# A change to a kernel

A Trainium2 kernel in raw Bass. Each change is traced through the code before it is run; then its result is given, and at the end why.

## The inputs

From the reference program:

~~~python
D_MODEL = 1024
BATCH = 1
SEQ = 512
DEPTH = 1
HEAD_DIM = 64
BRANCH_W = D_MODEL // 4
N_BRANCH = 4
N_HEADS = BRANCH_W // HEAD_DIM
SC_K = 3
SB_BLOCK = 128
SSM_GROUPS = 2
SSM_STATE = 64
SSM_CONV_K = 4
SSM_CHUNK = 256
SSM_CONV_DIM = BRANCH_W + 2 * SSM_GROUPS * SSM_STATE
MOBA_BLOCK = 256
MOBA_TOPK = 3
MOBA_QCHUNK = 128
SEQ_MULTIPLE = 256
FFN_HIDDEN = ((8 * D_MODEL + 3 * 256 - 1) // (3 * 256)) * 256
RMS_EPS = 1e-6
W_A_IN = 3 * BRANCH_W
W_B_IN = 3 * BRANCH_W
W_C_IN = BRANCH_W + SSM_CONV_DIM + N_HEADS
W_D_IN = 3 * BRANCH_W
W_G_IN = N_BRANCH * D_MODEL
IN_SPLITS = [W_A_IN, W_A_IN + W_B_IN, W_A_IN + W_B_IN + W_C_IN,
             W_A_IN + W_B_IN + W_C_IN + W_D_IN]
N_IN = W_A_IN + W_B_IN + W_C_IN + W_D_IN + W_G_IN
CHUNK = 64
EPS = 1e-6
ATT_HEADS = 16
ATT_KV_HEADS = 2
ATT_GROUP = ATT_HEADS // ATT_KV_HEADS
ATT_WIDTH = ATT_HEADS * HEAD_DIM
KV_WIDTH = ATT_KV_HEADS * HEAD_DIM
WINDOW = 128
WINDOW_CHUNKS = WINDOW // CHUNK
ROPE_THETA = 500000.0
def setup_inputs(seed=0):
    out = dict(first_inputs(seed))
    for name, value in second_inputs(seed + 1).items():
        if name != "x":
            out[name + "_2"] = value
    return out
def setup_inputs(seed=0):
    import zlib
    import numpy as np
    out = dict(_drawn_inputs(seed))
    spreads = {}
    factors = {'ssm_conv_b': 4.486,
     'ssm_norm_g': 6.155,
     'norm2_g': 4.616,
     'final_g': 2.75,
     'norm_g_2': 3.039,
     'b_merge_2': 24.563,
     'att_sinks_2': 64.0,
     'sg_b_2': 2.889,
     'sg_ln_g_2': 8.0,
     'sg_ln_b_2': 28.96}
    for name, (base, spread) in spreads.items():
        noise = np.random.default_rng([zlib.crc32(name.encode()), seed]).standard_normal(out[name].shape)
        drawn = base * np.exp(spread * noise) if base else spread * noise
        out[name] = __import__('jax').numpy.asarray(drawn.astype(out[name].dtype))
    for name, factor in factors.items():
        out[name] = (out[name] * factor).astype(out[name].dtype)
    return out
~~~

## The kernel

This version passes the check below. Parts that the changes do not touch are left out, as marked.

~~~python
import numpy as np
import concourse.bass as bass
from concourse import mybir
from contextlib import ExitStack
from dataclasses import dataclass
SEQ, DM = 512, 1024
P = 128
KD = DM // P
TT = SEQ // P
HEADS, DH = 4, 64
BW = HEADS * DH
FFN = 2816
# ... lines 13 to 16 left out
UC = 256
HALF = SEQ // 2
KB = 1024
IN_XA, IN_BG, IN_CG = 0, BW, 2 * BW
# ... lines 21 to 43 left out
class Seven:
# ... lines 45 to 47 left out
    T0: int
    base: int
    kt: int
    kind: str
    i: int
# ... lines 53 to 59 stand in the diff
    AX = mybir.AxisListType
    EXP_LN, EXP_TANH = "natural_log_exp_and_others", "exp_and_others"
    ctx = ExitStack()
    with ctx:
        base = (nc.sbuf_base + 31) // 32 * 32
        def place(name, shape, kb, dt=f32):
            return nc.alloc_sbuf_tensor_at(name, shape, dt, offset=base + int(kb * KB))
        sems = {}
        def sem(name):
            if name not in sems:
                sems[name] = ctx.enter_context(nc.semaphore(name))
            return sems[name]
        raw = place("raw", [P, 2, 8, UC], 0)
        whi = place("whi", [P, 2, 8, UC], 16, f32r)
        wlo = place("wlo", [P, 2, 8, UC], 32, f32r)
# ... lines 75 to 77 left out
        xT = place("xT", [P, KD, SEQ], 60)
        hh = place("hh", [P, KD, SEQ], 76, f32r)
        hl = place("hl", [P, KD, SEQ], 92, f32r)
        c1 = place("c1", [P, 640], 108)
        ones_r = place("ones_r", [P, P], 110.5, f32r)
        prm = place("prm", [P, NPAR], 112)
# ... lines 84 to 90 stand in the diff
        merged = place("merged", [P, KD, SEQ], Z0)
        yh = [place(f"yh{i}", [P, 2, SEQ], Z0 + 16 + 8 * i, f32r) for i in range(2)]
        yl = [place(f"yl{i}", [P, 2, SEQ], Z0 + 20 + 8 * i, f32r) for i in range(2)]
        U0 = Z0 + 32
        mh = place("mh", [P, KD, SEQ], U0, f32r)
        ml = place("ml", [P, KD, SEQ], U0 + 16, f32r)
# ... lines 97 to 105 left out
        ks = place("ks", [P, 2, SEQ], U0 + 12)
        bmx = place("bmx", [P, SEQ], Z0 + 8)
        cmx = place("cmx", [P, SEQ], Z0 + 10)
        ydh = place("ydh", [P, 2, SEQ], U0, f32r)
        ydl = place("ydl", [P, 2, SEQ], U0 + 4, f32r)
        qb = place("qb", [P, 2, SEQ], Z0 + 64)
        kb = place("kb", [P, 2, SEQ], Z0 + 68)
        vb = place("vb", [P, TT, BW], Z0 + 72)
        T0 = Z0 + 76
# ... lines 115 to 121 stand in the diff
        stsp = place("stsp", [P, 1280], T0 + 9)
        mp = place("mp", [P, 1280], T0 + 4)
        mpt = place("mpt", [P, 1280], T0 + 9)
        stp = place("stp", [P, 1280], U0 + 16)
        msq = place("msq", [P, 2, SEQ], Z0 + 28)
        msqh = place("msqh", [P, 2, SEQ], U0 + 28, f32r)
# ... lines 128 to 195 left out
        blk_b = [place(f"blk_b{i}", [P, 2, 512], Z0 + at) for i, at in enumerate((64, 68, 90, 94))]
        q_hi = place("q_hi", [P, 4, 512], Z0, f32r)
        x_hi = [place(f"x_hi{i}", [P, 4, 512], Z0 + at, f32r) for i, at in enumerate((84, 72))]
# ... lines 199 to 204 stand in the diff
        ident = c1[:, 0:128]
        u_incl = c1[:, 128:256]
# ... lines 207 to 216 stand in the diff
        dts = sml[:, 40:56]
        dts2 = sml[:, 56:72]
        dtq = sml[:, 72:88]
        adt = sml[:, 88:104]
        adt_past = sml[:, 40:52]
        acs = sml[:, 104:120]
        ealog = sml[:, 120:124]
# ... lines 224 to 235 left out
        lrs = sml[:, 228:232]
        row_sq = sml[:, 172:180].rearrange("p (t h) -> p t h", h=2)
        row_b = sml[:, 180:184]
        row_sq2 = sml[:, 184:186]
        half_c = sml[:, 232:252]
        G = [ctx.enter_context(nc.psum_tensor(f"gemm{i}", [P, 512], f32)) for i in range(4)]
# ... lines 242 to 248 stand in the diff
        w_score = mix01[:, :].rearrange("p (h e c) -> p h e c", h=2, e=2)
        def w_min(v):
# ... lines 251 to 259 left out
        def as_f32(ap):
            return ap.bitcast(f32)
# ... lines 262 to 270 left out
        def cols(w, c0, n, k0=0, k=KD):
            return w[k0 * P:(k0 + k) * P, bass.ds(c0, n)].rearrange("(k p) c -> p k c", p=P)
# ... lines 273 to 283 left out
        for part in FFN_PARTS:
# ... lines 285 to 303 left out
        def group(kind, n0, count, kt=4):
# ... lines 305 to 325 left out
        def blocks(t, slot, b, count=1):
# ... lines 327 to 344 left out
        Y, X, Z, W = 0, 1, 2, 3
# ... lines 346 to 386 left out
        K_GROUPS = (slice(0, 2), slice(2, 4))
        def later(ks):
            return slice(4 + ks.start, 4 + ks.stop)
        def raw_count(n):
            def dmas(m):
                return 2 if N_VV <= m < N_VV + 2 or n_b0 <= m < n_c0 or n_d0 <= m <= n_e0 else 1
            return 16 * sum(dmas(m) for m in range(n % 2, n + 1, 2))
# ... lines 394 to 402 stand in the diff
                if n >= 2:
# ... lines 404 to 420 stand in the diff
                    if c is None:
                        for i, cv in enumerate((IN_VD, IN_VB)):
                            load(n, cols(w_in, cv, UC, 4 * (n - N_VV), 4), raw[:, n % 2, i::2, :])
                    else:
                        load(n, cols(w_in, c, UC))
                if n == 7:
                    sp.wait_ge(sem("ya"), 2)
                    sp.wait_ge(sem("silu"), 4)
                    for half, whole in ((bmx, bm), (cmx, cm)):
# ... lines 430 to 436 stand in the diff
                    for j in range(2):
                        u, slot = 2 * i + j, (n0 + j) % 2
# ... lines 439 to 441 left out
                        sp.wait_ge(sem("lo_done"), 2 * u + 2 * (n0 - 1))
# ... lines 443 to 469 left out
            sp.wait_ge(sem("tile_done"), tiles_before(n_c0))
            for f, (n0, part, h0) in enumerate(ffn_units):
# ... lines 472 to 489 left out
                sp.wait_ge(sem("tile_done"), tiles_before(n0 + part))
                sp.dma_start(cs2[:, :, :], cst2a.rearrange("p (a s) -> p a s", a=2)).then_inc(sem("c2_in"), 16)
                sp.dma_start(lng[:, :], ln_g.partition_broadcast(P)).then_inc(sem("c2_in"), 16)
                stream(n0 + part + 2, 2, down_from(2 * UC))
                sp.wait_ge(sem("tile_free"), tiles_before(n0 + part))
                sp.dma_start(lnb[:, :], ln_b.partition_broadcast(P)).then_inc(sem("c2_in"), 16)
                sp.dma_start(bsb[:, :, :].rearrange("p g i -> p (g i)"), sg_b.partition_broadcast(P)).then_inc(sem("c2_in"), 16)
# ... lines 497 to 499 left out
            sp.wait_ge(sem("tile_done"), tiles_before(n_e0))
# ... lines 501 to 507 left out
                        sp.wait_ge(sem("lo_done"), 4 * p + 2 * (n0 + j - 1))
# ... lines 509 to 552 left out
            sp.wait_ge(sem("tile_done"), T_END)
# ... lines 554 to 558 left out
            for t, h, done, count in ((2, 0, "out_dve", 1), (2, 1, "out_act", 1), (3, 0, "out_dve", 2), (3, 1, "out_act", 2),
                                      (0, 0, "row_pre", 15), (0, 1, "out_dve", 3), (1, 0, "out_act", 3), (1, 1, "out_dve", 4)):
                sp.wait_ge(sem(done), count)
# ... lines 562 to 564 left out
        def _(pool):
            def rest(n, s, with_b=False):
                pool.wait_ge(sem("hi_done"), n + 1)
# ... lines 568 to 570 left out
                for j in range(2):
                    for k in (0, 4):
                        a = lambda t: t[:, s, k:k + 4, j * P:(j + 1) * P]
                        last = nc.gpsimd.tensor_tensor(a(wlo), a(raw), as_f32(a(whi)), ALU.subtract)
                    last.then_inc(sem("lo_done"), 1)
            def rests(n0, n1, with_b=False):
                if (n1 - n0) // 2:
                    with pool.Fori(0, (n1 - n0) // 2) as i:
                        for s in range(2):
# ... lines 580 to 594 stand in the diff
            sub, mult = ALU.subtract, ALU.mult
            def plain_rest(u, b, f, k):
                return nc.gpsimd.tensor_tensor(part_of(wlo, u, b), raw_block(u, f, k), as_f32(part_of(whi, u, b)), sub)
            def first_rests(u):
                pool.wait_ge(sem("s_hi"), 5 * u.w + 1)
                plain_rest(u, A11, 0, 0)
                plain_rest(u, A12, 0, 1).then_inc(sem("lo_done"), 1)
            def fourth_rest(u):
                pool.wait_ge(sem("hi_done"), u.n + 1)
                pool.wait_ge(sem("s_made"), 3 * u.w + 3)
                plain_rest(u, A22, 1, 1).then_inc(sem("lo_done"), 1)
# ... lines 606 to 680 left out
            for t, h, count in ((1, 0, 2), (0, 0, 2), (2, 1, 4), (3, 1, 6)):
                pool.wait_ge(sem("row_sq"), count)
# ... lines 683 to 687 left out
            tt(o, o, rcol[:, 0:1].broadcast_to((P, 512)), mult).then_inc(sem("row_pre"), 1)
# ... lines 689 to 706 left out
        def _(pe):
            mm = nc.tensor.matmul
            def gemm_fm(T, n, s, xh, xl, kts, col, first, whi_=whi, wlo_=wlo, hooks=None, ready=None):
                bank = bank_of(T) if isinstance(T, int) else G[T[1]]
# ... lines 711 to 718 stand in the diff
                    if ready:
                        pe.wait_ge(sem(ready[0]), ready[1] + k + 1)
                    w = whi_[:, s, k, col:col + P]
                    mm(bank[:, :], w, xh[:, k, :], start=(k == 0), stop=False)
                    mm(bank[:, :], w, xl[:, k, :], start=False, stop=False)
                    if hooks and 2 * k + 2 in hooks:
                        hooks[2 * k + 2]()
                if whi_ is whi:
                    pe.wait_ge(sem("lo_done"), 2 * n + 1 + col // P)
                for k in range(kts):
                    last = mm(bank[:, :], wlo_[:, s, k, col:col + P], xh[:, k, :], start=False, stop=(k == kts - 1))
                    if hooks and 2 * kts + k + 1 in hooks:
                        hooks[2 * kts + k + 1]()
                last.then_inc(sem("tile_done"), 1)
            def wide_unit(n, half, T0, hook):
                s = n % 2
                for t in range(TT):
                    o, tok = bank_of(T0 + t)[:, :], slice(t * P, (t + 1) * P)
                    if half == 0:
                        pe.wait_ge(sem("tile_free"), free_before(T0 + t))
                    if t == 0:
                        pe.wait_ge(sem("hi_done"), n + 1)
# ... lines 741 to 744 left out
                    if t == 0:
                        pe.wait_ge(sem("lo_done"), 2 * n + 2)
# ... lines 747 to 749 left out
                    if half == 1:
                        last.then_inc(sem("tile_done"), 1)
# ... lines 752 to 760 left out
            def unit_last_k(n, xh, xl, kts, ready, between=None, between_at=0, hooks=None):
                last_k, s = kts - 1, n % 2
                tiles = [(bank_of(tiles_before(n) + j), j * P) for j in range(2)]
                for j, (bank, col) in enumerate(tiles):
                    pe.wait_ge(sem("tile_free"), free_before(tiles_before(n) + j))
                    if j == 0:
                        pe.wait_ge(sem("hi_done"), n + 1)
# ... lines 768 to 775 left out
                    pe.wait_ge(sem("lo_done"), 2 * n + 1 + j)
# ... lines 777 to 781 left out
                for bank, col in tiles:
                    w = whi[:, s, last_k, col:col + P]
# ... lines 784 to 824 stand in the diff
                    o = M[0][32 * (k % 4):32 * (k % 4) + 32, :]
                    last = mm(o, wdt[:, k, :], xT[:, k, :], start=(k < 4), stop=(k >= 4), tile_position=(0, 32 * (k % 4)))
# ... lines 827 to 841 left out
            def st_acs():
# ... lines 843 to 845 left out
                mm(M[3][:, HEADS:TT * HEADS], ones, adt_past, start=False, stop=True).then_inc(sem("acs_ps"), 1)
# ... lines 847 to 875 left out
            def st_mn(g):
                if g:
                    pe.wait_ge(sem("yrstd"), g)
                else:
                    pe.wait_ge(sem("warm"), 2)
                pe.wait_ge(sem("ysq_lo"), g + 1)
                mm(M[1][:, :], ones_r[:, :], msqh[:, g, :], start=True, stop=False)
                mm(M[1][:, :], ones_r[:, :], msql[:, g, :], start=False, stop=True).then_inc(sem("ysum_ps"), 1)
# ... lines 884 to 946 left out
            stages = {"dt": st_dt, "dtT": st_dtT, "xsT": st_xsT, "acs": st_acs, "cb": st_cb, "mh1": st_mh1, "mh2": st_mh2,
                      "mn": st_mn, "mo1": st_mo1, "mo2": st_mo2, "mo3": st_mo3, "st1": st_st1, "st2": st_st2,
# ... lines 949 to 967 stand in the diff
                n = n_b0 + i
                s = n % 2
# ... lines 970 to 980 left out
            def seven_products(u, x, ready):
# ... lines 982 to 984 left out
                def product(o, b, xi, lo_ready=None):
# ... lines 986 to 991 left out
                    if lo_ready:
                        pe.wait_ge(sem("lo_done"), lo_ready)
# ... lines 994 to 1006 left out
                product(bank(u, X)[:, x_a12], A12, 1).then_inc(sem("part_ps"), 1)
# ... lines 1008 to 1011 left out
                pe.wait_ge(sem("hi_done"), n + 1)
                product(bank(u, W)[:, w_a22], A22, 6, 2 * n + 2).then_inc(sem("part_ps"), 1)
                pe.wait_ge(sem("s_lo"), 3 * w + 2)
                product(bank(u, X)[:, x_s2], S2, 4).then_inc(sem("part_ps"), 1)
                pe.wait_ge(sem("s3_lo"), w + 1)
                product(bank(u, Z)[:, right], S3, 5).then_inc(sem("tile_done"), 1)
                pe.wait_ge(sem("s_lo"), 3 * w + 3)
                product(bank(u, W)[:, w_s4], S4, 2).then_inc(sem("tile_done"), 1)
# ... lines 1020 to 1030 left out
                        pe.wait_ge(sem("warm"), 2)
# ... lines 1032 to 1051 left out
                last.then_inc(sem("r_ps"), 1)
# ... lines 1053 to 1057 left out
                last.then_inc(sem("r_ps"), 1)
# ... lines 1059 to 1094 left out
                    pe.wait_ge(sem("w_o"), m)
# ... lines 1096 to 1113 left out
            for p in range(4):
                n = n_qz + 2 * p
                for u in range(2):
                    for j in range(2):
                        gemm_fm(tiles_before(n + u) + j, n + u, (n + u) % 2, hh, hl, KD, j * P, j == 0,
                                hooks={at: w_slot for at in W_AT[2 * u + j]} if p else {4: (sum_both, turn_rows)[j]} if u == 0 else None)
# ... lines 1120 to 1134 left out
            made = {A11: ("t_lo", 8), A12: ("t_lo", 9), S1: ("t_lo", 5), A22: ("t_lo", 10), S2: ("t_lo", 6), S3: ("t_lo", 7),
# ... lines 1136 to 1215 left out
        def _(act):
            fn = nc.scalar.activation
            def split(n, i=0):
                if n >= N_UNITS:
                    return
                act.wait_ge(sem(f"raw_in{n % 2}"), 32 * i + raw_count(n))
                if n in FIRST_HALF:
                    act.wait_ge(sem("half_done"), FIRST_HALF.index(n) + 1)
                elif n >= 2:
                    act.wait_ge(sem("tile_done"), 4 * i + tiles_before(n - 1))
                s = n % 2
                a = lambda t: t[:, s].rearrange("p k c -> p (k c)")
                if n_b0 <= n < n_c0:
                    fn(a(whi_b), a(raw_b), ACT.Copy)
                fn(a(whi), a(raw), ACT.Copy).then_inc(sem("hi_done"), 1)
            links = [0]
            def link(ins):
                links[0] += 1
                ins.then_inc(sem("act_link"), 1)
                act.wait_ge(sem("act_link"), links[0])
            def rsqrt(dst, mean_of, n):
                link(fn(dst, mean_of, ACT.Ln, scale=1.0 / n, bias=pcol("eps", 0)))
# ... lines 1238 to 1267 stand in the diff
                fn(dta, dta, ACT.Exp, scale=-1.0).then_inc(sem("dt_exp"), 1)
            def st_cb(g):
# ... lines 1270 to 1275 left out
            def st_mh1(h):
                act.wait_ge(sem("seg"), h + 1)
                fn(dec[:, :], dec[:, :], ACT.Exp).then_inc(sem("decay"), 1)
            def st_mn(g):
                act.wait_ge(sem("ysum_ps"), g + 1)
                act.preload_act_table_set(EXP_LN)
                rsqrt(mrs[:, g, :], M[1][:, :], P).then_inc(sem("yrstd"), 1)
# ... lines 1283 to 1310 left out
            def st_st1(h):
# ... lines 1312 to 1321 left out
                fn(stl[:, :], stl[:, :], ACT.Exp, scale=-1.0).then_inc(sem("st_act"), 1)
# ... lines 1323 to 1326 left out
                fn(stl[:, :], stl[:, :], ACT.Exp).then_inc(sem("st_act"), 1)
# ... lines 1328 to 1341 left out
            def st_mh2(h):
                if h % 2:
                    act.wait_ge(sem("y_mid"), h // 2 + 1)
                    fn(msqh[:, h // 2, :], sz[:, h // 2, :], ACT.Square).then_inc(sem("y_sq"), 1)
                    fn(msq[:, h // 2, :], sz[:, h // 2, :], ACT.Square).then_inc(sem("y_sq"), 1)
# ... lines 1347 to 1353 stand in the diff
                        if i >= 1:
                            act.wait_ge(sem("silu"), i)
# ... lines 1356 to 1367 left out
            for i in range(N_B):
                n = n_b0 + i
                for j in range(2):
# ... lines 1371 to 1375 left out
                    if i // 4 == 3:
                        m = t - 24
                        act.wait_ge(sem("m_sum"), m + 1)
                        fn(mh[:, m, :], merged[:, m, :], ACT.Copy, scale=0.5).then_inc(sem("m_hi"), 1)
                    run_mix(stages, 24 + t)
            for p in range(4):
                for j in range(2):
# ... lines 1383 to 1388 left out
                    fn(hh[:, m, :], xT[:, m, :], ACT.Copy, scale=pcol("g2", m)).then_inc(sem("h_hi"), 1)
                    fn(SQ0[m % 2][:, :], xT[:, m, :], ACT.Square).then_inc(sem("sq12"), 1)
                    fn(hn[:, m, :], xT[:, m, :], ACT.Copy, scale=pcol("g2", m)).then_inc(sem("hn"), 1)
# ... lines 1392 to 1394 left out
            rsqrt(R[:, :], M[0][:, :], DM).then_inc(sem("R2"), 1)
            def t_his():
                for i, made in ((0, 1), (1, 2), (3, 3), (2, 4)):
                    act.wait_ge(sem("t_made"), made)
                    fn(t_hi[:, i], t_sum[i][:, :, :], ACT.Copy).then_inc(sem("t_hi"), 1)
            def first_his(u):
                act.wait_ge(sem(f"raw_in{u.n % 2}"), raw_count(u.n))
                if u.first:
                    act.wait_ge(sem("tile_done"), tiles_before(u.n - 1))
# ... lines 1404 to 1411 left out
            def fourth_hi(u):
                if not u.first:
                    act.wait_ge(sem("part_ps"), 5 * u.w - 1)
                fn(part_of(whi, u, A22), raw_block(u, 1, 1), ACT.Copy).then_inc(sem("hi_done"), 1)
# ... lines 1416 to 1424 left out
                        act.wait_ge(sem("tile_done"), u.T)
# ... lines 1426 to 1430 left out
                    act.wait_ge(sem("tile_done"), u.T if u.first else u.T - 1)
# ... lines 1432 to 1434 left out
                    act.wait_ge(sem("tile_done"), u.T)
# ... lines 1436 to 1447 left out
                fn(whi[:, n % 2], raw[:, n % 2], ACT.Copy).then_inc(sem("hi_done"), 1)
# ... lines 1449 to 1512 left out
                    fn(hh[:, m, :], xT[:, m, :], ACT.Copy, scale=fgng[:, m:m + 1]).then_inc(sem("h_hi"), 1)
# ... lines 1514 to 1557 left out
                act.wait_ge(sem("w_o"), m + 1)
# ... lines 1559 to 1604 left out
                act.wait_ge(sem("tile_done"), T + 1)
# ... lines 1606 to 1661 left out
            def sum_highs(g):
                ks = K_GROUPS[g]
# ... lines 1664 to 1670 left out
            squares = [0]
# ... lines 1672 to 1709 left out
            act.wait_ge(sem("tile_done"), T_END - 2)
# ... lines 1711 to 1750 left out
            act.wait_ge(sem("row_sq"), squares[0])
            link(fn(rcol[:, 1:2], row_sq2[:, 1:2], ACT.Ln, scale=1.0 / DM, bias=row_b[:, 1:2]))
            fn(rcol[:, 1:2], rcol[:, 1:2], ACT.Exp, scale=-0.5).then_inc(sem("R2"), 1)
            row_out(1, 0, 5, 11)
        @block.vector
        def _(dve):
            v = nc.vector
            tt, ts, stt = v.tensor_tensor, v.tensor_scalar, v.scalar_tensor_tensor
            links = [0]
            def link(ins):
                links[0] += 1
                ins.then_inc(sem("dve_link"), 1)
                dve.wait_ge(sem("dve_link"), links[0])
            def tile_ready(T):
                dve.wait_ge(sem("tile_done"), T + 1)
# ... lines 1766 to 1773 left out
            def scaled_tm(T, dsts, w):
                tile_ready(T)
                for i, (t, dst) in enumerate(dsts):
# ... lines 1777 to 1796 stand in the diff
            dve.wait_ge(sem("wdt_in"), 16)
            tt(wdt[:, :, 0:HEADS], wdt_in[:, :, :], pcol("g1", 0, KD).unsqueeze(2).broadcast_to((P, KD, HEADS)), ALU.mult)\
# ... lines 1799 to 1806 left out
            def silu_out(i, dst, val):
                dve.wait_ge(sem("sig"), i + 1)
                stt(out=dst, in0=etmp[:, :], scalar=1.0, in1=val, op0=ALU.add, op1=ALU.mult).then_inc(sem("silu"), 1)
# ... lines 1810 to 1818 left out
            def st_dt():
                dve.wait_ge(sem("dt_ps"), 1)
                tt(dtf[:, :], M[0][:, :], R[:, :], ALU.mult).then_inc(sem("dt_f"), 1)
            def st_dtT():
# ... lines 1823 to 1825 left out
                tt(by_head, by_head, pcol("dtb", 0, 4).unsqueeze(1).broadcast_to((P, TT, HEADS)), ALU.add).then_inc(sem("dt_f"), 1)
# ... lines 1827 to 1835 left out
                for d in (15, 13, 11, 9, 7, 5, 3):
                    link(stt(out=dtq, in0=dtq, scalar=1.0 / d, in1=dts2, op0=ALU.add, op1=ALU.mult))
# ... lines 1838 to 1844 stand in the diff
                link(v.tensor_copy(adt_past[:, 0:HEADS], adt[:, 0:HEADS]))
                for m in range(1, TT - 1):
# ... lines 1847 to 1893 left out
            def st_ml(g):
                dve.wait_ge(sem("y_sq"), 2 * g + 2)
                tt(msql[:, g, :], msq[:, g, :], as_f32(msqh[:, g, :]), ALU.subtract).then_inc(sem("ysq_lo"), 1)
            def st_mn(g):
# ... lines 1898 to 1901 left out
                tt(yl[1][:, g, :], sz[:, g, :], as_f32(yh[1][:, g, :]), ALU.subtract).then_inc(sem("yc_lo"), 1)
# ... lines 1903 to 1956 left out
            def st_st3(h):
                out_lo("yb_hi", yh[0], yl[0], "yb_lo", h)
# ... lines 1959 to 1964 stand in the diff
                    if n == 0:
# ... lines 1966 to 1971 stand in the diff
                            for f in range(2):
                                conv_a(f)
                            for f in range(2):
                                dve.wait_ge(sem("ya_hi"), f + 1)
                                tt(yl[0][:, f, :], xa[:, f, :], as_f32(yh[0][:, f, :]), ALU.subtract).then_inc(sem("ya_lo"), 1)
# ... lines 1977 to 1994 left out
            for i in range(N_B):
                n, br = n_b0 + i, i // 4
                for j in range(2):
# ... lines 1998 to 2000 left out
                    tt(g, G[T % 4][:, :], R[:, :], ALU.mult).then_inc(sem("tile_free"), 1)
# ... lines 2002 to 2020 left out
            def accumulate(acc, sq, m, count):
                if m == 0:
                    v.tensor_copy(acc[:, :], sq[0][:, :]).then_inc(sem("acc"), 1)
                else:
                    dve.wait_ge(sem("acc"), count)
                    tt(acc[:, :], acc[:, :], sq[m % 2][:, :], ALU.add).then_inc(sem("acc"), 1)
            def add_residual(T, m):
                tile_ready(T)
                tt(xT[:, m, :], xT[:, m, :], G[T % 4][:, :], ALU.add).then_inc(sem("tile_free"), 1)
            for m in range(KD):
                add_residual(tiles_before(n_c0) + m, m)
                dve.wait_ge(sem("h_hi"), KD + m + 1)
                stt(out=hl[:, m, :], in0=xT[:, m, :], scalar=pcol("g2", m), in1=as_f32(hh[:, m, :]),
                    op0=ALU.mult, op1=ALU.subtract).then_inc(sem("h_lo"), 1)
# ... lines 2035 to 2122 left out
                    dve.wait_ge(sem("tile_done"), u.T + 1)
# ... lines 2124 to 2134 left out
                dve.wait_ge(sem("tile_done"), u.T + 2)
# ... lines 2136 to 2140 left out
            for f, (n0, part, h0) in enumerate(ffn_units):
# ... lines 2142 to 2153 left out
                T0 = tiles_before(n0 + part)
# ... lines 2155 to 2183 left out
                    dve.wait_ge(sem("h_hi"), 2 * KD + m + 1)
                    stt(out=hl[:, m, :], in0=xT[:, m, :], scalar=fgng[:, m:m + 1], in1=as_f32(hh[:, m, :]),
                        op0=ALU.mult, op1=ALU.subtract).then_inc(sem("h_lo"), 1)
# ... lines 2187 to 2214 left out
            dve.wait_ge(sem("r_ps"), 2)
# ... lines 2216 to 2229 left out
                dve.wait_ge(sem("r_ps"), 3)
# ... lines 2231 to 2256 left out
                tt(att_t[:, :], M[3][:, :], za_tile(m), ALU.mult).then_inc(sem("w_o"), 1)
# ... lines 2258 to 2297 left out
                        dve.wait_ge(sem("w_o"), m - 3)
# ... lines 2299 to 2441 left out
            def late_sums(g):
                ks = K_GROUPS[g]
# ... lines 2444 to 2447 left out
            def late_rests(g):
                ks = K_GROUPS[g]
# ... lines 2450 to 2458 left out
            def first_sum(g):
                ks = slice(2 * g, 2 * g + 2)
                dve.wait_ge(sem("y2_sum"), ks.stop)
                tt(o_sum[0][:, ks], y2[:, ks, HALF:], y2[:, ks, 0:HALF], ALU.subtract).then_inc(sem("t_made"), 1)
            def first_rest(g):
                ks = slice(2 * g, 2 * g + 2)
# ... lines 2465 to 2535 left out
def constants():
    i = np.arange(P)
    f = np.float32
    cst1 = np.concatenate([np.eye(P, dtype=f), (i[:, None] <= i[None, :]).astype(f), np.ones((P, P), f),
# ... lines 2540 to 2547 left out
    cst2a = np.concatenate([np.tile(cos, (2, 1)), np.tile(sin, (2, 1))], 1)
    return cst1, cst2a
def kernel(x, norm1_g, w_in, conv_a_w, ssm_conv_w, ssm_conv_b, ssm_dt_bias, ssm_a_log, ssm_d, ssm_norm_g, w_branch,
# ... lines 2551 to 2556 left out
    par = np.ascontiguousarray(np.concatenate([
        col(norm1_g), col(conv_a_w), col(ssm_conv_w), col(ssm_conv_b), col(ssm_norm_g),
        np.repeat(np.asarray(ssm_d).reshape(2, 2).T, 64, axis=0), col(norm2_g), col(final_g), col(norm_g_2), col(b_merge_2),
        col(final_g_2), row(att_sinks_2), row(ssm_dt_bias), row(ssm_a_log),
        np.full((P, 1), EPS, np.float32)], axis=1))
# ... lines 2562 to 2568 stand in the diff
        "w_ao": a(w_att_out_2)[0], "w_so": a(w_sg_out_2)[0], "w_o2": a(w_o_2)[0].reshape(2, 4, P, 2, 512).transpose(0, 3, 2, 1, 4),
    }
# ... lines 2571 to 2577 left out
~~~

## The check

Each version is built for the chip and then run in the instruction-level simulator with its race detector on. The run must end, and the outputs must be finite and agree with the reference within bounds. A version can fail by a data race, a semaphore race, a deadlock, NaN or inf, wrong values, a read of memory that it has not written, or a refusal by the build. The simulator fills memory that was never written with NaN and refuses most reads of bytes that still belong to an earlier tile.

## Change 1, to the kernel above

~~~diff
--- before.py
+++ after.py
@@ -53,7 +53,7 @@
     first: bool
     last: bool
     c0: int
-def build_program(nc, x, par, cst1, cst2a, w_in, w_branch, w_o, w_gu, w_down, w_in2, sg_w, sg_b, ln_g,
+def build_program(nc, xt, par, cst1, cst2a, w_in, w_branch, w_o, w_gu, w_down, w_in2, sg_w, sg_b, ln_g,
                   ln_b, fg2_row, w_ao, w_so, w_o2, out):
     f32, f32r = mybir.dt.float32, mybir.dt.float32r
     ALU, ACT = mybir.AluOpType, mybir.ActivationFunctionType
@@ -84,7 +84,9 @@
         sml = place("sml", [P, 256], 113)
         R = place("R", [P, SEQ], 114)
         Z0 = 116.0
-        xtm = place("xtm", [P, TT, DM], Z0)
+        x_sq = place("x_sq", [P, KD, SEQ], Z0)
+        x_sqh = place("x_sqh", [P, SEQ], Z0 + 12, f32r)
+        x_sql = place("x_sql", [P, SEQ], Z0 + 14, f32r)
         xa = place("xa", [P, 2, SEQ], Z0)
         bgate = place("bgate", [P, 2, SEQ], Z0 + 4)
         cbuf = place("cbuf", [P, 2, SEQ + 2], Z0 + 8)
@@ -115,7 +117,6 @@
         gt = place("gt", [P, 2, SEQ], T0)
         xbuf = place("xbuf", [P, 4, SEQ + 3], T0)
         etmp = place("etmp", [P, SEQ], T0 + 8.25)
-        sqjunk = place("sqjunk", [P, DM], T0)
         cbs = place("cbs", [P, 1280], T0 + 4)
         dec = place("dec", [P, 1280], T0 + 9)
         stl = place("stl", [P, 1280], T0 + 4)
@@ -199,6 +200,7 @@
         xr = [place(f"xr{t}", [P, DM], Z0 + 16 + 4 * t) for t in range(4)]
         fg2b = place("fg2b", [P, DM], Z0 + 68)
         sq_junk = place("sq_junk", [P, 512], Z0 + 104)
+        r_diag = place("r_diag", [P, SEQ], Z0 + 26)[:, :]
         dtf = place("dtf", [P, SEQ], Z0 + 28)
         wdt = place("wdt", [P, KD, 32], Z0 + 24)
         wdt_in = place("wdt_in", [P, KD, HEADS], Z0 + 25)
@@ -207,10 +209,9 @@
         ones = c1[:, 256:384]
         neg_strict = c1[:, 384:512]
         negmask = c1[:, 512:640]
-        warm = place("warm", [P, P], T0)[:, :]
+        warm = place("warm", [P, P], U0)[:, :]
         def pcol(name, i, n=1):
             return prm[:, PAR[name][0] + i:PAR[name][0] + i + n]
-        ss = sml[:, 0:4]
         rcol = sml[:, 4:8]
         dtv = sml[:, 8:24]
         dta = sml[:, 24:40]
@@ -242,7 +243,9 @@
         mix01 = ctx.enter_context(nc.psum_tensor("mix01", [P, 1024], f32))
         M = [mix01[:, 0:512], mix01[:, 512:1024]] + [ctx.enter_context(nc.psum_tensor(f"mix{i}", [P, 512], f32)) for i in (2, 3)]
         SQ0, SQ1, SQ2 = M[0:2], M[0:2], M[2:4]
-        TURN = (M[0], M[1], M[2], M[3], G[1], G[2], G[3], M[0])
+        X_PIECES = (slice(0, 1), slice(1, 2), slice(2, 4), slice(4, 6), slice(6, 8))
+        FIRST_IN = ("first_raw0", "first_raw1", "first_raw2", "raw_in0")
+        WARM = 15
         STEPS = KD * TT
         W_AT = ((12,), (4, 20), (12,), (4, 20))
         W_END = STEPS + 5
@@ -394,9 +397,8 @@
         block = ctx.enter_context(nc.Block())
         @block.sync
         def _(sp):
-            def load_x(q):
-                sp.dma_start(xtm[:, :, q * 256:(q + 1) * 256],
-                             x[:, q * 256:(q + 1) * 256].rearrange("(t p) c -> p t c", p=P)).then_inc(sem(f"x_in{q}"), 16)
+            def load_x(i):
+                sp.dma_start(xT[:, X_PIECES[i], :], xt[:, X_PIECES[i], :]).then_inc(sem(f"x_in{i}"), 16)
             def load(n, src, dst=None):
                 sp.dma_start(raw[:, n % 2] if dst is None else dst, src).then_inc(sem(f"raw_in{n % 2}"), 16)
             def slot_free(n):
@@ -404,17 +406,12 @@
                     sp.wait_ge(sem("lo_done"), 2 * (n - 1))
             a_cols = (IN_XA, IN_BG, IN_CG, IN_X, IN_BC, IN_Z, IN_QD, IN_KD, None, None, IN_QB, IN_KB)
             def first_weights(q):
-                sp.dma_start(raw[:, 0, 4 * q:4 * q + 4, 0:P], cols(w_in, IN_XA, P, 4 * q, 4)).then_inc(sem(f"first_raw{q}"), 16)
+                sp.dma_start(raw[:, 0, 2 * q:2 * q + 2], cols(w_in, IN_XA, UC, 2 * q, 2)).then_inc(sem(FIRST_IN[q]), 16)
             load_x(0)
             load_x(1)
-            first_weights(0)
-            sp.wait_ge(sem("x_in0"), 16)
-            load_x(2)
-            first_weights(1)
-            sp.wait_ge(sem("x_in1"), 16)
-            load_x(3)
-            sp.wait_ge(sem("first_raw1"), 16)
-            load(0, cols(w_in, IN_XA + P, P), raw[:, 0, :, P:])
+            for q in range(1, 4):
+                first_weights(q)
+                load_x(q + 1)
             for n, c in enumerate(a_cols):
                 if n >= 1:
                     slot_free(n)
@@ -430,7 +427,7 @@
                         for to in (0, 64):
                             sp.dma_start(half[to:to + 64, :], whole[64 - to:P - to, :]).then_inc(sem("bc_swapped"), 16)
                 if n == 1:
-                    sp.dma_start(c1[:, P:], cst1[:, P:]).then_inc(sem("c1_in"), 16)
+                    sp.dma_start(c1[:, :], cst1).then_inc(sem("c1_in"), 16)
                     sp.dma_start(wdt_in[:, :, :], cols(w_in, IN_DT, HEADS)).then_inc(sem("wdt_in"), 16)
             def stream(n0, count, sources):
                 with sp.Fori(0, count // 2) as i:
@@ -580,15 +577,12 @@
                             rest(2 * i + n0 + s, (n0 + s) % 2, with_b)
                 if (n1 - n0) % 2:
                     rest(n1 - 1, (n1 - 1) % 2, with_b)
-            for j in range(2):
-                if j == 1:
-                    pool.wait_ge(sem("hi_done"), 1)
-                for k in (0, 4):
-                    if j == 0:
-                        pool.wait_ge(sem("first_hi"), k // 4 + 1)
-                    a = lambda t: t[:, 0, k:k + 4, j * P:(j + 1) * P]
-                    last = nc.gpsimd.tensor_tensor(a(wlo), a(raw), as_f32(a(whi)), ALU.subtract)
-                last.then_inc(sem("lo_done"), 1)
+            for q in range(4):
+                pool.wait_ge(sem("first_hi" if q < 3 else "hi_done"), q + 1 if q < 3 else 1)
+                a = lambda t: t[:, 0, 2 * q:2 * q + 2]
+                last = nc.gpsimd.tensor_tensor(a(wlo), a(raw), as_f32(a(whi)), ALU.subtract)
+                if q % 2:
+                    last.then_inc(sem("lo_done"), 1)
             rests(1, n_b0)
             rests(n_b0, n_c0, True)
             rests(n_c0, HIDDEN[0][0].n)
@@ -711,8 +705,6 @@
                 Tv = T if isinstance(T, int) else T[0]
                 if not isinstance(T, int) or T >= 4:
                     pe.wait_ge(sem("tile_free"), free_before(T) if isinstance(T, int) else Tv - 3)
-                else:
-                    pe.wait_ge(sem("xg_kept"), T + 1)
                 if first:
                     pe.wait_ge(sem("hi_done"), n + 1)
                 for k in range(kts):
@@ -784,41 +776,34 @@
                     mm(bank[:, :], w, xh[:, last_k, :], start=False, stop=False)
                     mm(bank[:, :], w, xl[:, last_k, :], start=False, stop=False)
                     mm(bank[:, :], wlo[:, s, last_k, col:col + P], xh[:, last_k, :], start=False, stop=True).then_inc(sem("tile_done"), 1)
-            def turn_in(m):
-                pe.wait_ge(sem(f"x_in{m // 2}"), 16)
-                if m == KD - 1:
-                    pe.wait_ge(sem("xg_kept"), 1)
-                for t in range(TT):
-                    last = nc.tensor.transpose(TURN[m][:, t * P:(t + 1) * P], xtm[:, t, m * P:(m + 1) * P], ident)
-                last.then_inc(sem("xT_ps"), 1)
-            def first_tile():
-                bank = G[0]
-                def idle_products(count):
-                    for i in range(count):
-                        mm(bank[:, 0:P], warm, warm, start=True, stop=True)
+            def first_unit():
                 pe.wait_ge(sem("warm"), 1)
-                idle_products(9)
-                pe.wait_ge(sem("ident_in"), 16)
-                for m in range(2):
-                    turn_in(m)
-                idle_products(2)
-                for m in range(2, 4):
-                    turn_in(m)
-                idle_products(2)
+                for i in range(WARM):
+                    mm(G[0][:, 0:P], warm, warm, start=True, stop=True)
+                def low_products(ks):
+                    for k in ks:
+                        for j in range(2):
+                            last = mm(G[j][:, :], wlo[:, 0, k, j * P:(j + 1) * P], hh[:, k, :], start=False, stop=(k == KD - 1))
+                            if k == KD - 1:
+                                last.then_inc(sem("tile_done"), 1)
                 for k in range(KD):
-                    if k in (2, 4):
-                        turn_in(k + 2)
-                        turn_in(k + 3)
-                    if k in (0, 4):
-                        pe.wait_ge(sem("first_hi"), k // 4 + 1)
-                    if k == KD - 2:
+                    pe.wait_ge(sem("first_hi" if k < 6 else "hi_done"), k // 2 + 1 if k < 6 else 1)
+                    for part, made in ((hh, "h_hi"), (hl, "h_lo")):
+                        pe.wait_ge(sem(made), k + 1)
+                        for j in range(2):
+                            mm(G[j][:, :], whi[:, 0, k, j * P:(j + 1) * P], part[:, k, :], start=(k == 0 and part is hh), stop=False)
+                    if k == 5:
                         pe.wait_ge(sem("lo_done"), 1)
-                    for i in {KD - 2: range(0, 4), KD - 1: range(4, KD - 1)}.get(k, ()):
-                        mm(bank[:, :], wlo[:, 0, i, 0:P], hh[:, i, :], start=False, stop=False)
-                    pe.wait_ge(sem("h_lo"), k + 1)
-                    mm(bank[:, :], whi[:, 0, k, 0:P], hh[:, k, :], start=(k == 0), stop=False)
-                    mm(bank[:, :], whi[:, 0, k, 0:P], hl[:, k, :], start=False, stop=False)
-                mm(bank[:, :], wlo[:, 0, KD - 1, 0:P], hh[:, KD - 1, :], start=False, stop=True).then_inc(sem("tile_done"), 1)
+                    if k in (5, 6):
+                        low_products((2 * k - 10, 2 * k - 9))
+                pe.wait_ge(sem("lo_done"), 2)
+                low_products(range(4, KD))
+            def sum_squares():
+                pe.wait_ge(sem("c1_in"), 16)
+                pe.wait_ge(sem("warm"), 2)
+                pe.wait_ge(sem("sq_sum"), 2)
+                mm(M[0][:, :], ones_r[:, :], x_sqh[:, :], start=True, stop=False)
+                mm(M[0][:, :], ones_r[:, :], x_sql[:, :], start=False, stop=True).then_inc(sem("r_ps"), 1)
             def st_dt():
                 pe.wait_ge(sem("wdt"), 1)
                 for k in range(KD):
@@ -949,19 +934,14 @@
                       "st3": st_st3}
             for n in range(N_A):
                 def after(j, n=n):
-                    if n == 1 and j == 0:
-                        pe.wait_ge(sem("c1_in"), 16)
-                        pe.wait_ge(sem("x_kept"), KD - 4)
-                        pe.wait_ge(sem("rcol"), 1)
-                        for t in range(TT):
-                            last = nc.tensor.transpose(M[0][:, t * P:(t + 1) * P], rcol[:, t:t + 1].broadcast_to((P, P)), ident)
-                        last.then_inc(sem("r_ps"), 1)
                     run_mix(stages, 2 * n + j)
                 if N_VV <= n < N_VV + 2:
                     wide_unit(n, n - N_VV, tiles_before(N_VV), lambda t: after(t // 2) if t % 2 else None)
                 elif n == 0:
-                    first_tile()
-                    gemm_fm(1, 0, 0, hh, hl, KD, P, True)
+                    first_unit()
+                elif n == 1:
+                    gemm_fm(2, 1, 1, hh, hl, KD, 0, True)
+                    gemm_fm(3, 1, 1, hh, hl, KD, P, False, hooks={6: sum_squares})
                 else:
                     unit_fm(n, after=after)
             for i in range(N_B):
@@ -1238,30 +1218,33 @@
                 return fn(dst, dst, ACT.Exp, scale=-0.5)
             def sigmoid(dst, src, scale=1.0):
                 return fn(dst, src, ACT.Tanh, scale=scale)
-            act.dma_start(ident, cst1[:, 0:P]).then_inc(sem("ident_in"), 16)
+            act.dma_start(raw[:, 0, 0:2], cols(w_in, IN_XA, UC, 0, 2)).then_inc(sem(FIRST_IN[0]), 16)
             act.dma_start(prm[:, :], par).then_inc(sem("start_in"), 16)
             act.preload_act_table_set(EXP_LN)
             act.wait_ge(sem("start_in"), 16)
             for m in range(KD):
-                if m in (2, 4):
-                    q = m // 2 - 1
-                    act.wait_ge(sem(f"first_raw{q}"), 16)
-                    fn(whi[:, 0, 4 * q:4 * q + 4, 0:P], raw[:, 0, 4 * q:4 * q + 4, 0:P], ACT.Copy).then_inc(sem("first_hi"), 1)
-                act.wait_ge(sem("xT_ps"), m + 1)
-                fn(hh[:, m, :], TURN[m][:, :], ACT.Copy, scale=pcol("g1", m)).then_inc(sem("h_hi"), 1)
-            act.wait_ge(sem("raw_in0"), 16)
-            fn(whi[:, 0, :, P:], raw[:, 0, :, P:], ACT.Copy).then_inc(sem("hi_done"), 1)
-            for m in (1, 2, 3, 7):
-                act.wait_ge(sem("h_lo"), m + 1)
-                fn(xT[:, m, :], TURN[m][:, :], ACT.Copy).then_inc(sem("x_kept"), 1)
+                for i, piece in enumerate(X_PIECES):
+                    if piece.start == m:
+                        act.wait_ge(sem(f"x_in{i}"), 16)
+                fn(hh[:, m, :], xT[:, m, :], ACT.Copy, scale=pcol("g1", m)).then_inc(sem("h_hi"), 1)
+                q = (m + 1) // 2
+                if m % 2 and q < 4:
+                    act.wait_ge(sem(FIRST_IN[q]), 16)
+                    if q == 1:
+                        act.wait_ge(sem("first_hi"), 1)
+                    fn(whi[:, 0, 2 * q:2 * q + 2], raw[:, 0, 2 * q:2 * q + 2], ACT.Copy).then_inc(sem("first_hi" if q < 3 else "hi_done"), 1)
+            def squares(ms):
+                for m in ms:
+                    fn(x_sq[:, m, :], xT[:, m, :], ACT.Square).then_inc(sem("x_sq"), 1)
+            squares(range(3))
             split(1)
-            for t in range(TT):
-                if t >= 1:
-                    act.wait_ge(sem("ss"), t)
-                fn(sqjunk[:, :], xtm[:, t, :], ACT.Square, accum_out=ss[:, t:t + 1]).then_inc(sem("ss"), 1)
-            act.wait_ge(sem("ss"), TT)
-            rsqrt(rcol, ss, DM).then_inc(sem("rcol"), 1)
-            fn(ealog, pcol("alog", 0, 4), ACT.Exp).then_inc(sem("rcol"), 1)
+            squares(range(3, KD))
+            act.wait_ge(sem("sq_sum"), 1)
+            fn(x_sqh[:, :], x_sq[:, 0, :], ACT.Copy).then_inc(sem("x_sq"), 1)
+            split(2)
+            act.wait_ge(sem("r_ps"), 1)
+            rsqrt(R[:, :], M[0][:, :], DM).then_inc(sem("R"), 1)
+            fn(ealog, pcol("alog", 0, 4), ACT.Exp).then_inc(sem("R"), 1)
             act.preload_act_table_set(EXP_TANH)
             def st_dtT():
                 act.wait_ge(sem("dt_abs"), 1)
@@ -1347,7 +1330,7 @@
             stages["mh2"] = st_mh2
             for n in range(N_A):
                 for j in range(2):
-                    if j == 0 and n >= 1:
+                    if j == 0 and n >= 2:
                         split(n + 1)
                     i = 2 * n + j - 7
                     if 0 <= i < 6:
@@ -1777,20 +1760,25 @@
                     last = ts(dst, G[T % 4][:, i * w:(i + 1) * w], rcol[:, t:t + 1], None, ALU.mult)
                 last.then_inc(sem("tile_free"), 1)
             v.memset(warm, 0.0).then_inc(sem("warm"), 1)
+            dve.wait_ge(sem(FIRST_IN[0]), 16)
+            v.tensor_copy(whi[:, 0, 0:2], raw[:, 0, 0:2]).then_inc(sem("first_hi"), 1)
             dve.wait_ge(sem("start_in"), 16)
-            dve.wait_ge(sem("ident_in"), 16)
             for m in range(KD):
                 dve.wait_ge(sem("h_hi"), m + 1)
-                stt(out=hl[:, m, :], in0=TURN[m][:, :], scalar=pcol("g1", m), in1=as_f32(hh[:, m, :]),
+                stt(out=hl[:, m, :], in0=xT[:, m, :], scalar=pcol("g1", m), in1=as_f32(hh[:, m, :]),
                     op0=ALU.mult, op1=ALU.subtract).then_inc(sem("h_lo"), 1)
-                for g in {1: (0,), KD - 1: (4, 5, 6)}.get(m, ()):
-                    v.tensor_copy(xT[:, g, :], TURN[g][:, :]).then_inc(sem("xg_kept"), 1)
+            for m in range(1, KD):
+                dve.wait_ge(sem("x_sq"), m + 1)
+                last = tt(x_sq[:, 0, :], x_sq[:, 0, :], x_sq[:, m, :], ALU.add)
+                if m < KD - 1:
+                    link(last)
+            last.then_inc(sem("sq_sum"), 1)
+            dve.wait_ge(sem("c1_in"), 16)
+            v.tensor_copy(ones_r[:, :], ones).then_inc(sem("warm"), 1)
+            dve.wait_ge(sem("x_sq"), KD + 1)
+            tt(x_sql[:, :], x_sq[:, 0, :], as_f32(x_sqh[:, :]), ALU.subtract).then_inc(sem("sq_sum"), 1)
             ts(half_c, pcol("cw", 0, 20), 0.5, None, ALU.mult)
             tt(fgng, pcol("fg", 0, 8), pcol("ng2", 0, 8), ALU.mult)
-            dve.wait_ge(sem("r_ps"), 1)
-            link(v.tensor_copy(R[:, :], M[0][:, :]))
-            dve.wait_ge(sem("c1_in"), 16)
-            v.tensor_copy(ones_r[:, :], ones).then_inc(sem("warm"), 1)
             v.memset(cbuf[:, :, 0:2], 0.0)
             link(v.memset(xbuf[:, :, 0:3], 0.0))
             link(v.memset(wdt[:, :, :], 0.0))
@@ -1838,7 +1826,7 @@
                 link(stt(out=dtq, in0=dtq, scalar=1.0, in1=dts, op0=ALU.add, op1=ALU.mult))
                 link(ts(dtv, dtv, 0.0, None, ALU.max))
                 link(stt(out=dtv, in0=dtq, scalar=2.0, in1=dtv, op0=ALU.mult, op1=ALU.add))
-                dve.wait_ge(sem("rcol"), 2)
+                dve.wait_ge(sem("R"), 2)
                 stt(out=adt.rearrange("p (t h) -> p t h", h=HEADS), in0=dtv.rearrange("p (t h) -> p t h", h=HEADS), scalar=-1.0,
                     in1=ealog.unsqueeze(1).broadcast_to((P, TT, HEADS)), op0=ALU.mult, op1=ALU.mult).then_inc(sem("adt"), 1)
                 dve.wait_ge(sem("adt"), 1)
@@ -1959,6 +1947,7 @@
             none = lambda *a: None
             stages = {"dt": st_dt, "dtT": st_dtT, "xsT": st_xsT, "acs": st_acs, "mh1": st_mh1, "mask": st_mask, "mhm": st_mhm,
                       "mh2": st_mh2, "ml": st_ml, "mn": st_mn, "mo1": st_mo1, "mo2": none, "mo3": st_mo3, "st1": st_st1, "st2": none, "st3": st_st3}
+            dve.wait_ge(sem("R"), 1)
             for n in range(N_A):
                 for j in range(2):
                     T = tiles_before(n) + j
@@ -1966,6 +1955,10 @@
                         scaled(T, xa[:, j, :])
                     elif n == 1:
                         scaled(T, bgate[:, j, :])
+                        if j == 1:
+                            by_tile = r_diag.rearrange("p (t c) -> p t c", t=TT)
+                            link(tt(by_tile, R[:, :].rearrange("p (t c) -> p t c", t=TT), ident.unsqueeze(1).broadcast_to((P, TT, P)), ALU.mult))
+                            link(v.tensor_reduce(rcol, by_tile, AX.X, ALU.add))
                     elif n == 2:
                         scaled(T, cbuf[:, j, 2:])
                         if j == 1:
@@ -2562,7 +2555,7 @@
     cst1, cst2a = constants()
     a = np.asarray
     arrays = {
-        "x": a(x)[0], "par": par, "cst1": cst1, "cst2a": cst2a, "w_in": a(w_in)[0], "w_branch": a(w_branch)[0],
+        "xt": a(x)[0].T.reshape(KD, P, SEQ).transpose(1, 0, 2), "par": par, "cst1": cst1, "cst2a": cst2a, "w_in": a(w_in)[0], "w_branch": a(w_branch)[0],
         "w_o": a(w_o)[0], "w_gu": a(w_gate_up)[0], "w_down": a(w_down)[0], "w_in2": a(w_in_2)[0], "sg_w": a(sg_w_2)[0].transpose(2, 0, 1),
         "sg_b": a(sg_b_2).reshape(-1), "ln_g": a(sg_ln_g_2).reshape(-1), "ln_b": a(sg_ln_b_2).reshape(-1),
         "fg2_row": a(final_g_2).reshape(-1),
~~~

### Trace

1. Diff hunks in order.
- `x` becomes `xt`.
- `xtm` becomes `x_sq` (Z0..+16), `x_sqh` (+12) and `x_sql` (+14).
- `sqjunk` and `ss` go. `r_diag` comes at Z0+26. `warm` moves from T0 to U0.
- `TURN` goes. `X_PIECES`, `FIRST_IN` and `WARM` come.
- SP: x loads go straight into `xT` in five pieces, weights in pairs of k, and c1 whole.
- Pool: four first rests.
- PE: `first_unit` (G[0], G[1]) and `sum_squares` (M[0]); the `xg_kept` wait and the transposes go; n == 1 becomes two `gemm_fm` calls.
- ACT: splits, squares, and `R` from M[0].
- DVE: first weight split, square sums, `rcol` from `r_diag`, and waits on `R`.
- Host: `xt` is transposed.

2. Is the host layout right? `x[0].T` is [1024,512]. After reshape (8,128,512) and transpose (1,0,2) it is [128,8,512], feature k*128+p, which is the old `xT`. `xt[:, X_PIECES[i], :]` matches the destination shape. The pieces 0, 1, 2-3, 4-5, 6-7 cover all eight. `load_x` runs for 0, 1, then q+1 = 2, 3, 4.

3. Does each weight pair arrive under the semaphore that is waited for? Pair 0 comes from the ACT queue on `first_raw0`, and DVE waits for 16. Pairs 1 and 2 use `first_raw1` and `first_raw2`, pair 3 uses `raw_in0`. ACT at m=1 takes q=1, at m=3 q=2, at m=5 q=3; at m=7 q=4 is excluded. `raw_in0` gets one DMA for unit 0, so 16 agrees with `raw_count(0)`, and unit 2 ends at 32 as before. Load 2 is issued after `lo_done` >= 2, hence after the first `raw_in0` was consumed.

4. `first_hi` now has two incrementing engines. Can a wait be met by the wrong one? DVE gives 1. ACT has `if q == 1: act.wait_ge(sem("first_hi"), 1)` before its own copy, so 2 and 3 always follow. Pool waits 1, 2, 3, then `hi_done` 1. PE waits k//2+1 for k<6 and `hi_done` for k=6, 7. The values are unambiguous.

5. Low halves: Pool increments `lo_done` after q=1 (k 0..3) and q=3 (k 4..7). PE at k=5 waits for 1 and uses wlo 0,1; at k=6 it uses 2,3; after the loop it waits for 2 and uses 4..7. Each wlo is used once per bank. `start` is true only for k=0 with `hh`, once in G[0] and once in G[1]. These are separate banks, so neither clears the other's bits. The idle products in G[0] precede and are cleared. `tile_done` reaches 2, as `tiles_before(1)` needs.

6. hh and hl: ACT waits for `x_in` at piece starts, scales by g1 after `start_in`, and increments `h_hi` to 8. DVE waits `h_hi` m+1 before reading `xT`, so the DMA is covered through ACT. `h_lo` reaches 8 and PE waits for both. Later PE reads of `xT` in `st_dt` inherit the same chain.

7. Square sums share memory: x_sq[k] lies at Z0+2k, so `x_sqh` is x_sq[6] and `x_sql` is x_sq[7]. Is either overwritten too soon? DVE at m=1 waits `x_sq` 2, at m=4 waits 5, at m=7 waits 8. Each add but the last is linked, which matters because the Trainium skill's Vector page says program order does not make a same-engine read-after-write safe. The last add increments `sq_sum`. ACT waits 1, then writes `x_sqh`; x_sq[6] and x_sq[7] have been read. DVE waits `x_sq` 9 before `x_sql`, which also proves its last add completed. PE waits `sq_sum` 2, so both halves are there.

8. Then `xa`, `bgate` and `cbuf` reuse Z0. The `cbuf` memset touches Z0+8 and Z0+8+2056 B, in x_sq[4] and x_sq[5], already summed. `cbuf` ends at Z0+8+4112 B, 16 bytes into `x_sqh`; that write is at n=2, after `dve.wait_ge(sem("R"), 1)`. R follows `r_ps`, which follows PE's reads. The `xa` write over x_sq[0] is after the same wait.

9. M[0]: can `st_dt` overwrite it while ACT's Ln reads? `wdt` is no longer behind a reader of M[0], so that wait alone does not order it. However, PE calls `run_mix` first for n=2, after a tile with T >= 4, which waited `tile_free`. That increment comes from DVE's `scaled` for T=0, behind `R` >= 1. Ln is therefore complete. The skill's PSUM rule on bank collisions is kept by this chain.

10. Does skipping `run_mix` at positions 2 and 3 lose a PE stage? The schedule table is left out. Nothing printed places a stage there, and `st_dt` previously needed `wdt`, which came only after the n=1 transposes.

11. Any circular wait? SP issues load 1 and c1 without a `lo_done` wait. ACT: squares, split(1) on `raw_in1`, `sq_sum` 1, split(2) on `tile_done` 2 and `raw_in0` 32, then `r_ps`. PE finishes unit 0 without any of these. Load 2 needs `lo_done` 2, from Pool after `hi_done` 1, which ACT gave early. Tile 2 needs `hi_done` 2 (split 1) and `lo_done` 3. Tile 3's hook at 2k+2=6 waits for c1, `warm` 2 and `sq_sum` 2; DVE reaches these before its wait for `R`. No cycle. The loop's splits start at n=2 with split(3), so split(2) occurs once.

12. Whi slot 0 under split(2): PE is done by `tile_done` 2, and Pool by the `lo_done` that released load 2.

13. R values: ones times the sum of squares gives every partition the token total; Ln with 1/DM and eps, a link, then Exp(-0.5). `r_diag` keeps R[p, t*128+p], and the reduction over the last axis gives `rcol[p,t]`. Both are linked, ident is behind `c1_in`, and all operands are fp32 SBUF. `r_diag` spans Z0+26..28, clear of `wdt`, `wdt_in` and `dtf`; `yh[1]` overlaps it but is a much later output. The positional order in `v.tensor_reduce(rcol, by_tile, AX.X, ALU.add)` cannot be checked from printed lines.

14. `warm` at U0: memset, then `warm` 1, then PE reads. Consumers that fill U0 depend on later tiles. The old T0 place would have met the xbuf memset; it is gone.

15. Names: `squares` is a function first and rebound to a list much later, after its calls. Waits on `rcol`, `ss`, `x_kept`, `xg_kept` and `ident_in` vanish in the printed code along with their increments. `r_ps` still gets one increment here, so its later counts 2 and 3 stand.

16. Weighing: no fault was found. The riskiest new access is ACT's read of M[0] against `st_dt`; `dve.wait_ge(sem("R"), 1)` closes it through `tile_free`. The remaining doubt lies in the unprinted stage table and buffers. The forecast is a pass.

Verdict before the run: it passes the check (chance of passing: 84 in 100).

### Result

The version passed the check. It also gave the right result on a Trainium2 chip.

## Why change 1 passed

A near version failed with a data race:

~~~text
RaceCondition: Single-core race (core 0)
WRITE(sqjunk_94) without proper synchronization with prior op READ(warm_200) which is PE instruction #15, but this WRITE is only synchronized with PE instructions through #0.
Prior Instruction I-1661 :  PE Matmult out=[dt.float32@gemm0_set:[[512, 128], [1, 128]]] in=[dt.float32@warm_200_set:[[128, 128], [1, 128]], dt.float32@warm_200_set:[[128, 128], [1, 128]]] start_tensor_calc=True stop_tensor_calc=True tile_size=(128, 128) tile_position=(0, 0) 
[cut]
~~~

From that version to this one (the hunks that bear on the fault; 15 others are left out):

~~~diff
--- before.py
+++ after.py
@@ -116,5 +118,4 @@
         xbuf = place("xbuf", [P, 4, SEQ + 3], T0)
         etmp = place("etmp", [P, SEQ], T0 + 8.25)
-        sqjunk = place("sqjunk", [P, DM], T0)
         cbs = place("cbs", [P, 1280], T0 + 4)
         dec = place("dec", [P, 1280], T0 + 9)
@@ -208,8 +210,7 @@
         neg_strict = c1[:, 384:512]
         negmask = c1[:, 512:640]
-        warm = place("warm", [P, P], T0)[:, :]
+        warm = place("warm", [P, P], U0)[:, :]
         def pcol(name, i, n=1):
             return prm[:, PAR[name][0] + i:PAR[name][0] + i + n]
-        ss = sml[:, 0:4]
         rcol = sml[:, 4:8]
         dtv = sml[:, 8:24]
@@ -1230,14 +1234,16 @@
                         act.wait_ge(sem("first_hi"), 1)
                     fn(whi[:, 0, 2 * q:2 * q + 2], raw[:, 0, 2 * q:2 * q + 2], ACT.Copy).then_inc(sem("first_hi" if q < 3 else "hi_done"), 1)
+            def squares(ms):
+                for m in ms:
+                    fn(x_sq[:, m, :], xT[:, m, :], ACT.Square).then_inc(sem("x_sq"), 1)
+            squares(range(3))
             split(1)
-            for t in range(TT):
-                if t >= 1:
-                    act.wait_ge(sem("ss"), t)
-                if t % 2 == 0:
-                    act.wait_ge(sem(f"rows_in{t // 2}"), 16)
-                fn(sqjunk[:, :], xtm[:, t, :], ACT.Square, accum_out=ss[:, t:t + 1]).then_inc(sem("ss"), 1)
-            act.wait_ge(sem("ss"), TT)
-            rsqrt(rcol, ss, DM).then_inc(sem("rcol"), 1)
-            fn(ealog, pcol("alog", 0, 4), ACT.Exp).then_inc(sem("rcol"), 1)
+            squares(range(3, KD))
+            act.wait_ge(sem("sq_sum"), 1)
+            fn(x_sqh[:, :], x_sq[:, 0, :], ACT.Copy).then_inc(sem("x_sq"), 1)
+            split(2)
+            act.wait_ge(sem("r_ps"), 1)
+            rsqrt(R[:, :], M[0][:, :], DM).then_inc(sem("R"), 1)
+            fn(ealog, pcol("alog", 0, 4), ACT.Exp).then_inc(sem("R"), 1)
             act.preload_act_table_set(EXP_TANH)
             def st_dtT():
@@ -1757,15 +1763,21 @@
             dve.wait_ge(sem(FIRST_IN[0]), 16)
             v.tensor_copy(whi[:, 0, 0:2], raw[:, 0, 0:2]).then_inc(sem("first_hi"), 1)
-            dve.wait_ge(sem("start_in"), 32)
+            dve.wait_ge(sem("start_in"), 16)
             for m in range(KD):
                 dve.wait_ge(sem("h_hi"), m + 1)
                 stt(out=hl[:, m, :], in0=xT[:, m, :], scalar=pcol("g1", m), in1=as_f32(hh[:, m, :]),
                     op0=ALU.mult, op1=ALU.subtract).then_inc(sem("h_lo"), 1)
+            for m in range(1, KD):
+                dve.wait_ge(sem("x_sq"), m + 1)
+                last = tt(x_sq[:, 0, :], x_sq[:, 0, :], x_sq[:, m, :], ALU.add)
+                if m < KD - 1:
+                    link(last)
+            last.then_inc(sem("sq_sum"), 1)
+            dve.wait_ge(sem("c1_in"), 16)
+            v.tensor_copy(ones_r[:, :], ones).then_inc(sem("warm"), 1)
+            dve.wait_ge(sem("x_sq"), KD + 1)
+            tt(x_sql[:, :], x_sq[:, 0, :], as_f32(x_sqh[:, :]), ALU.subtract).then_inc(sem("sq_sum"), 1)
             ts(half_c, pcol("cw", 0, 20), 0.5, None, ALU.mult)
             tt(fgng, pcol("fg", 0, 8), pcol("ng2", 0, 8), ALU.mult)
-            dve.wait_ge(sem("r_ps"), 1)
-            link(v.tensor_copy(R[:, :], M[0][:, :]))
-            dve.wait_ge(sem("c1_in"), 16)
-            v.tensor_copy(ones_r[:, :], ones).then_inc(sem("warm"), 1)
             v.memset(cbuf[:, :, 0:2], 0.0)
             link(v.memset(xbuf[:, :, 0:3], 0.0))
~~~

The easiest place to break is the scratch tile of PE's idle products. `first_unit` reads `warm` `WARM = 15` times, and the new opening gives ACT and DVE no early wait on PE.

In the near version `warm` and `sqjunk` both stood at `T0`. ACT wrote `sqjunk[:, :]` after waits on loads, DVE and its own work only. The message names that write against the PE read of `warm_200`, instruction #15, likely the last idle product.

The rule, from the message, is that a write over bytes PE reads needs a wait reaching that read. Before the change `act.wait_ge(sem("xT_ps"), m + 1)` supplied it, since the transposes followed the idle products.

Here `sqjunk` is gone and `warm` is at `U0`. Either edit alone ends the overlap that the message names, but the move is needed besides. `v.memset(xbuf[:, :, 0:3], 0.0)` also writes at `T0`, and the change removes the `dve.wait_ge(sem("r_ps"), 1)` that stood before it. With `warm` left at `T0` that memset would likely race (not run).

The new scratch at `Z0` is apart from `warm`. Its own reuse is ordered by the `x_sq` and `sq_sum` waits, and then by `dve.wait_ge(sem("R"), 1)` before `xa` is written. The first writers of `U0` are not all printed; the clean race detector run covers them.

The trace in hindsight. The forecast was right. Step 14 decided it: `warm` at `U0` is clear of the `xbuf` memset, the danger of the kind that the near run shows. Steps 7 to 9 closed the reuse of `Z0` and `M[0]`. 

Step 14's claim about who fills `U0`, step 10's stage table and step 13's argument order rested on left-out or unprinted matter. The pass settles those three for this version. Step 16 ranked `M[0]` as the riskiest access, while the near run points to the bytes of `warm`.

To carry over. When a change removes an early cross-engine wait, list every tile placed over the scratch that the other engine still reads, and find for each first write a remaining wait that reaches the last of those reads.
